# Modulated layer with gated recurrence, Fourier mixing and a feed-forward block

A Trainium2 kernel in Tile, and a series of changes to it. Each change is traced through the code, then its result is given.

The kernel holds activations as eight blocks of 128 partitions by `T` columns and works through a list of `Step` objects, each with matmuls (`pe`), an evacuation (`post`) and weight `pieces` that `advance` fetches and prepares ahead. For most products TensorE multiplies operands split into a high and a low F32R part; ScalarE and VectorE make the splits, evacuate PSUM and do most of the elementwise work. Most SBUF tiles come from two tags, `T` in `tp` with 33 slots and `L` in `lp` with 4 slots, while weights pass through `wraw` and `whl`; results needed later are spilled to DRAM tensors such as `sgb_d`, `gbob_d` and `p_d`. In each iteration the loop runs `pre` of the next step, then `advance`, `before`, `pe`, tasks taken from `bg` where the cost model or `live()` allows it, `post` and `after`. Data dependencies and slot releases between the tiles order the engines.

## The inputs

The reference program's inputs, by name, type and shape:

~~~text
x_prompt: float32 [1, 128, 1024]
x_sample: float32 [1, 1024, 1024]
state_lru: float32 [1, 1, 2, 1024]
c: float32 [1, 1024]
c_ctx: float32 [1024]
norm1_g: float32 [1, 1024]
norm2_g: float32 [1, 1024]
ada_w: float32 [1, 1024, 6144]
ada_b: float32 [1, 6144]
w_in: float32 [1, 1024, 4608]
b_in: float32 [1, 4608]
conv_w: float32 [1, 4, 1024]
conv_b: float32 [1, 1024]
lru_wa: float32 [1, 2, 4, 256, 256]
lru_ba: float32 [1, 2, 1024]
lru_wx: float32 [1, 2, 4, 256, 256]
lru_bx: float32 [1, 2, 1024]
lru_lambda: float32 [1, 2, 1024]
w_lru_out: float32 [1, 1024, 1024]
w_fnet_out: float32 [1, 512, 1024]
w_out: float32 [1, 1024, 1024]
ffn_w_in: float32 [1, 1024, 5632]
ffn_w_out: float32 [1, 2816, 1024]
final_g: float32 [1024]
~~~

## The kernel

This version passes the check below. Parts that the changes do not touch are left out, as marked.

~~~python
import math
import sys
from contextlib import ExitStack
import numpy as np
import concourse.bass as bass
import concourse.tile as tile
from concourse import mybir
from concourse._compat import with_exitstack
F32 = mybir.dt.float32
F32R = mybir.dt.float32r
AF = mybir.ActivationFunctionType
ALU = mybir.AluOpType
PSUM = bass.MemoryType.PSUM
DRAM = bass.MemoryType.DRAM
P = 128
D = 1024
KD = D // P
LAT = 1024
CTX = 128
T = LAT + CTX
CH = T // 3
H = T // 2
HC = H // 2
NPRE = 6
NW = 33
NC = 34
C2 = 2 * NC
NF = 8 * NW + NC
FF = 2816
NJ = FF // P
GRPS = [[0, 1]] + [list(range(s, s + 4)) for s in range(2, NJ, 4)]
EPS = 1e-6
NT = 33
MARGIN = 2.0
_VECS = [("n1g", 8), ("n2g", 8), ("fg", 8), ("b_in", 36), ("cw", 32), ("cb", 8), ("ba", 16), ("bx", 16),
         ("lam", 16), ("st", 16), ("ada_b", 48), ("c", 16)]
VOFF, NV = {}, 0
# ... lines 38 to 40 left out
def v3(ap):
    return ap.rearrange("p (c n) -> p c n", c=3)
class Step:
    def __init__(self, t, pe, post=None, pieces=(), pre=None, before=None, quiet=False):
        self.t, self.pe, self.post, self.pieces, self.pre, self.before = t, pe, post, list(pieces), pre, before
        self.quiet, self.after = quiet, None
        self.cap = 3 - max(1, len(self.pieces))
@with_exitstack
def kernel_body(ctx: ExitStack, tc: tile.TileContext, xT, vecs, cbc, bfb, ada1, ada2, w_in, w_xf, gatew,
# ... lines 50 to 52 left out
    cst = ctx.enter_context(tc.tile_pool(name="cst", bufs=1))
    lp = ctx.enter_context(tc.tile_pool(name="lp", bufs=4))
    tp = ctx.enter_context(tc.tile_pool(name="tp", bufs=NT))
    sm = ctx.enter_context(tc.tile_pool(name="sm", bufs=2))
    psa = ctx.enter_context(tc.tile_pool(name="psa", bufs=2, space=PSUM))
    dr = ctx.enter_context(tc.tile_pool(name="dr", bufs=1, space=DRAM))
    pools, open_pools = {}, {}
    def open_pool(key, *defs, **kw):
        for g in reversed(open_pools.pop(key, [])):
            g.__exit__(None, None, None)
        gs = [tc.tile_pool(name=n, bufs=b, reuse_waits="tile", **kw) for n, b in defs]
        for (n, _), g in zip(defs, gs):
            pools[n.rstrip("0123456789")] = g.__enter__()
        open_pools[key] = gs
    def close_pools():
        for key in list(open_pools):
            open_pool(key)
    scope = {"w": 0}
    def scope_w(n):
        scope["w"] = n
        open_pool("w", *([("wraw%d" % n, 4), ("who%d" % n, 5)] if n == 1 else [("wraw%d" % n, 3), ("whl%d" % n, 3)]))
# ... lines 74 to 77 left out
    def live():
        held[:] = [t for t in held if sys.getrefcount(t) > 3]
        return len(held)
    def TT(name, dt=F32, shape=(P, T)):
        t = tp.tile(list(shape), dt, name=name, tag="T")
        held.append(t)
        return t
    def LL(name, shape=(P, T)):
        return lp.tile(list(shape), F32, name=name, tag="L")
    def Z(name="z"):
        return pools["psz"].tile([P, 3, 512], F32, name=name, tag="z")
    def G(name="g"):
        return pools["psg"].tile([P, 2, 512], F32, name=name, tag="g")
    def A(name="a"):
        return psa.tile([P, 512], F32, name=name, tag="a")
    gelu_d = dr.tile([KD, P, T], F32, name="gelu_d")
    p_d = dr.tile([KD, P, T], F32, name="p_d")
    sga_d = dr.tile([KD, P, T], F32, name="sga_d")
    sgb_d = dr.tile([KD, P, T], F32, name="sgb_d")
    gbob_d = dr.tile([KD, P, T], F32, name="gbob_d")
    x2_d = dr.tile([KD, P, T], F32, name="x2_d")
    s_d = dr.tile([NJ, P, T], F32, name="s_d")
    vec = cst.tile([P, NV], F32, name="vec")
    nc_s.dma_start(vec[:], vecs)
    ident = cst.tile([P, P], F32, name="ident")
# ... lines 103 to 117 left out
    def V(name, i=0, n=1):
        return vec[:, VOFF[name] + i:VOFF[name] + i + n]
    ones = cst.tile([P, P], F32, name="ones")
    nc_v.memset(ones, 1.0)
    omean = cst.tile([P, 2], F32, name="omean")
    nc_v.memset(omean, 1.0 / D)
    epst = cst.tile([P, 1], F32, name="epst")
    nc_v.memset(epst, EPS)
    stt = cst.tile([P, 16], F32, name="stt")
    s1 = cst.tile([P, 2, 8], F32, name="s1")
    b1 = cst.tile([P, 2, 8], F32, name="b1")
    mods = cst.tile([P, 4, 2, 8], F32, name="mods")
    s2 = cst.tile([P, 2, 8], F32, name="s2")
    spn = cst.tile([P, 16], F32, name="spn")
    spp = cst.tile([P, 16], F32, name="spp")
    csil = cst.tile([P, 16], F32, name="csil")
    nc_a.activation(csil, V("c", 0, 16), AF.Silu)
    csil3 = csil[:].rearrange("p (k v) -> p k v", v=2)
    c4 = cst.tile([P, 8, 4], F32R, name="c4")
    nc_v.tensor_copy(c4[:, :, 0:2], csil3)
    nc_v.tensor_sub(c4[:, :, 2:4], csil3, c4[:, :, 0:2].bitcast(F32))
    b4 = cst.tile([P, 8, 4], F32R, name="b4")
    sel = cst.tile([4, 2], F32, name="sel")
    bz = cst.tile([P, 4, 2], F32, name="bz")
# ... lines 142 to 145 left out
        def __init__(self, dma, prep, scope):
            self.dma, self.prep, self.scope = dma, prep, scope
    def raw_tile():
        return pools["wraw"].tile([P, 1024], F32, name="wr", tag="wr")
# ... lines 150 to 158 left out
    def piece_prep(i):
# ... lines 160 to 163 left out
        h = pools["whl"].tile([P, 2, 1024], F32R, name="hl", tag="hl")
# ... lines 165 to 183 left out
    def weave():
        for f in woven.pop(0) if woven else ():
            f()
    def mm3(ps, hl, wk, ks, xhi, xlo, first, last):
        for k in ks:
# ... lines 189 to 192 left out
            for i, (w, xx) in enumerate(passes):
                for c in range(3):
                    nc_t.matmul(ps[:, c, :CH], w, xx[:, c * CH:(c + 1) * CH],
                                start=(k == first and i == 0), stop=(k == last and i == 2))
    def split(src, hi, lo, eng=None):
        (eng or nc_v.tensor_copy)(hi, src)
        nc_v.tensor_sub(lo, src, hi.bitcast(F32))
# ... lines 200 to 210 left out
    def stat_rsqrt(st, n):
        r = sm.tile([P, 18], F32, name="r", tag="r")
        nc_a.activation(r[:, :2 * n], st[:, :2 * n], AF.Sqrt, bias=epst[:])
        rr = sm.tile([P, 18], F32, name="rr", tag="rr")
        nc_v.reciprocal(rr[:, :2 * n], r[:, :2 * n])
        return rr
    def stat_sum(acc, lo, hi):
        return stat_rsqrt(stat_mean(acc, (lo, hi)), (hi - lo) // P)
    def stat_bcast(rr, dst, skip=None):
        for t, o in enumerate(dst):
            dg = sm.tile([P, P], F32, name="dg", tag="dg", bufs=3)
# ... lines 222 to 273 left out
    def to_row(ps, n):
        row = LL("row", (P, 512))
        nc_a.copy(row[:4, :n], ps[:4, :n])
        return row
# ... lines 278 to 310 left out
    bg = []
    def drain(n=0):
        while len(bg) > n:
            bg.pop(0)[0]()
# ... lines 315 to 321 left out
    def zstep(piece, post, m, hi=None, lo=None, free=False):
        box = {}
        def pe(hl):
            ps = Z()
            box["ps"] = ps
            mm3(ps, hl[0], lambda k: k, range(KD), hi or hhi, lo or hlo, 0, KD - 1)
            if free:
                (hi or hhi).clear()
                (lo or hlo).clear()
        return Step(11.75, pe, lambda: post(box["ps"], m), [piece])
# ... lines 332 to 337 left out
    def ada_dot(w, out):
        for v in range(2):
            nc_v.scalar_tensor_tensor(env["j"], w, 1.0, env["c"][v], op0=ALU.mult, op1=ALU.mult,
                                      accum_out=out[:, v:v + 1])
# ... lines 342 to 346 left out
    def ada_tasks():
        def load(n):
            t = LL("adar", (P, 1024))
            nc_s.dma_start(t[:], ada2[2 + n // 8, n % 8])
            env[n] = t
        def start():
            c_load()
            for v in range(2):
                nc_a.activation(env["c"][v], env["c"][v], AF.Silu)
            load(0)
            load(1)
        def dot(n):
            if n + 2 < 32:
                load(n + 2)
            ada_dot(env[n], mods[:, n // 8, :, n % 8])
            del env[n]
        def fin():
            for q in range(4):
                for v in range(2):
                    nc_v.tensor_add(mods[:, q, v, :], mods[:, q, v, :], V("ada_b", 16 + 8 * q, 8))
            for v in range(2):
                nc_v.scalar_tensor_tensor(s2[:, v, :], mods[:, 2, v, :], 1.0, V("n2g", 0, 8),
                                          op0=ALU.add, op1=ALU.mult)
            env.clear()
        return [(start, 4.8, 0)] + [((lambda n=n: dot(n)), 0, 2.6) for n in range(32)] + [(fin, 0, 1.0)]
# ... lines 372 to 426 left out
        def f_load():
            e["gel"] = LL("gelr")
            nc_s.dma_start(e["gel"][:], gelu_d[b])
        def f_exp(d):
            a[d] = TT(f"a{b}{d}")
            nc_a.activation(a[d], r[d], AF.Exp, scale=spn[:, 8 * d + b:8 * d + b + 1])
        def f_tanh(d):
            nc_a.activation(r[d], r[d], AF.Tanh, scale=spp[:, 8 * d + b:8 * d + b + 1])
        def f_ix(d):
            nc_v.tensor_mul(gi[d], gi[d], xc[b])
        def f_sq(d):
            sq[d] = TT(f"sq{b}{d}")
            (nc_p, nc_v)[d].tensor_mul(sq[d], a[d], a[d])
        def f_m2(d):
            nc_v.scalar_tensor_tensor(r[d], sq[d], 1.0, r[d], op0=ALU.add, op1=ALU.mult)
        def f_sqrt(d):
            nc_a.activation(r[d], r[d], AF.Sqrt)
# ... lines 444 to 451 left out
                def rv(t, lo, hi):
                    return t[:, lo:hi][:, ::-1]
# ... lines 454 to 458 left out
        def f_rec():
            nc_v.tensor_add(sq[0], sq[0], sq[1])
# ... lines 461 to 477 left out
    F = {}
# ... lines 479 to 516 left out
    def dft_a(ct):
        c0 = (ct % 2) * P
        def part(q):
            X = fx["X", ct // 2]
            if q == 0:
                fx["U", ct] = TT("u", shape=(P, 2, NW, 16))
            uv = fx["U", ct].rearrange("p c w r -> p c r w")
            ps = A()
            for e in range(2):
                i = 2 * q + e
                nc_t.matmul(ps[:, e * 4 * NW:(e + 1) * 4 * NW], X[i // 4][:, i % 4, c0:c0 + P],
                            fx["dc"][:, 0:4 * NW], start=True, stop=True)
            pv = ps[:, :8 * NW].rearrange("p (e c r w) -> p c e r w", e=2, c=2, r=2)
            for c in range(2):
                o = uv[:, c, 4 * q:4 * q + 4, :].rearrange("p (e r) w -> p e r w", e=2)
                (nc_v.tensor_copy if c else nc_a.copy)(o, pv[:, c])
            cost["A"] += 0.5
            cost["D"] += 0.5
        def ctx_part():
            X = fx["X", ct // 2]
# ... lines 537 to 543 left out
    def dft_b(ct):
        def part(q):
            pair, o = ct // 2, ct % 2
            u = fx["U", ct].rearrange("p c w r -> p c (w r)")
            dc = fx["dc"]
            if o == 0 and q < 2:
                fx["va", pair, q] = TT("va", shape=(P, 2, 4, P))
            n = 2 if q < 2 else 1
            m = P if q < 2 else 16
            dst = fx["va", pair, q] if q < 2 else fx["vb"][:, pair:pair + 1]
            ps = A()
            pv = ps.rearrange("p (e i n) -> p e i n", e=2, i=2)
            for e in range(n):
                j = 2 * q + e
                for i in range(2):
                    nc_t.matmul(pv[:m, e, i, :], u[:, i, P * j:P * j + m], dc[:, 132 + i * P:132 + (i + 1) * P],
                                start=True, stop=True)
            nc_a.copy(dst[:m, :, 0:2, o * 64:o * 64 + 64], pv[:m, :n, :, 0:64])
            nc_v.tensor_copy(dst[:m, :, 2:4, o * 62:o * 62 + 62], pv[:m, :n, :, 64:126])
            for i in range(2):
                nc_v.tensor_copy(dst[:m, :, 3 - i, 124 + 2 * o:126 + 2 * o], pv[:m, :n, i, 126:128])
            if q == 2:
                del fx["U", ct]
            cost["A"] += 0.5
            cost["D"] += 0.9
        return [lambda q=q: part(q) for q in range(3)]
    def dft_c(pair, odd):
        def grid_part():
            f = F[pair, odd] = LL("F", (P, 2, NF))
            dc = fx["dc"]
            re, im = (3, 2) if odd else (0, 1)
# ... lines 575 to 581 left out
            for h in range(2):
                (nc_v.tensor_copy if h else nc_a.copy)(
                    f[:, h, :8 * NW].rearrange("p (r w) -> p r w", w=NW)[:, :, 0:32].rearrange(
                        "p r (j w) -> p j r w", j=4), pv[:, h])
            cost["A"] += 0.5
            cost["D"] += 0.5
        def rest_part():
            f = F.pop((pair, odd))
            dc, dx, vb, uc = fx["dc"], fx["dx"], fx["vb"], fx["uc"]
            re, im = (3, 2) if odd else (0, 1)
# ... lines 592 to 599 left out
            else:
                seq = [(dc[:, 388 + 64 * (1 - t):516 + 64 * (1 - t)], uc[:, 2 * pair + t, :C2]) for t in range(2)]
            for i, (w, xx) in enumerate(seq):
                nc_t.matmul(o, w, xx, start=(i == 0), stop=(i == len(seq) - 1))
            for h in range(2):
# ... lines 605 to 607 left out
            if odd:
                for r in (0, 32, 64):
                    nc_s.dma_start(nyq["f"][r + 4 * pair:r + 4 * pair + 4], f[124:128])
            i = 2 * pair + odd
            fhi[i] = TT(f"fhi{i}", F32R, (P, 2, NF))
            flo[i] = TT(f"flo{i}", F32R, (P, 2, NF))
            split(f, fhi[i], flo[i], nc_a.copy)
            if odd:
                for q in range(2):
                    del fx["va", pair, q]
                if pair == 1:
                    fx.clear()
                    x_, r = nyq["x"], nyq.pop("f")
                    nc_a.copy(x_[:72], r[:72])
                    nc_v.tensor_sub(x_[32:40], r[32:40], x_[32:40].bitcast(F32))
            cost["A"] += 1.0
            cost["D"] += 1.5
        return [grid_part, rest_part]
    def nyq_before():
        nyq["x"] = TT("nqx", F32R, (P, 2, NF))
        nyq["f"] = TT("nqf", F32, (P, 2, NF))
        nc_p.memset(nyq["f"][:72], 0.0)
        r = LL("nqr", (P, 1024))
        nc_p.memset(r[:72], 0.0)
        for o in (0, 32, 64):
            nc_s.dma_start(r[o:o + 8], w_fnq)
        w = nyq["w"] = TT("nqw", F32R, (P, 1024))
        nc_a.copy(w[:72], r[:72])
        nc_v.tensor_sub(w[64:72], r[64:72], w[64:72].bitcast(F32))
        cost["A"] += 1.1
        cost["D"] += 1.2
    lbox = {}
    def load_l(key, src, new=None):
        t = (new or LL)("ld")
        nc_s.dma_start(t[:], src)
        lbox[key] = t
    ob_op = {}
    def ob_item(m):
        box = {}
        def dma():
            box["r"] = raw_tile()
            nc_s.dma_start(box["r"][:], w_fnet[m])
        def prep():
            if m % 2 == 0:
                ob_op[m // 2] = pools["whl"].tile([P, 2, 1024], F32R, name="hl", tag="hl")
            h, r = ob_op[m // 2], box.pop("r")
            s = LL("fe", (P, 512))
            nc_v.tensor_add(s[:, 0:256], r[:, 0:256], r[:, 256:512])
            nc_v.tensor_sub(s[:, 256:512], r[:, 512:768], r[:, 768:1024])
            o = slice((m % 2) * 512, (m % 2) * 512 + 512)
            nc_a.copy(h[:, 0, o], s)
            nc_v.tensor_sub(h[:, 1, o], s, h[:, 0, o].bitcast(F32))
            cost["A"] += 0.6
            cost["D"] += 1.6
            return h
        return Item(dma, prep, 0)
    def ob_steps(m):
        box = {}
        def part(odd, hl):
            w = ob_op[m // 2]
            ps = box["ps"]
            for k in range(2):
                for i, (we, x_) in enumerate(((0, fhi), (0, flo), (1, fhi))):
                    o = (m % 2) * 512 + odd * 256 + k * P
                    for c in range(2):
                        nc_t.matmul(ps[:, c, :NF], w[:, we, o:o + P], x_[2 * k + odd][:, c, :],
                                    start=(not odd and k == 0 and i == 0), stop=(odd == 1 and k == 1 and i == 2),
                                    skip_group_check=odd == 1)
        def pe_e(hl):
            box["ps"] = G()
            part(0, hl)
            for c in range(2):
                nc_t.matmul(box["ps"][:, c, :NF], nyq["w"][:72, m * P:(m + 1) * P], nyq["x"][:72, c, :], start=False,
                            stop=True)
        def post_e():
            box["e"] = TT("eb", shape=(P, 2, NF))
            nc_a.copy(box["e"], box["ps"][:, :2, :NF])
            cost["A"] += 0.8
        def pe_o(hl):
            part(1, hl)
            if m % 2 == 1:
                del ob_op[m // 2]
            if m == KD - 1:
                fhi.clear()
                flo.clear()
                nyq.clear()
        def post_o():
            g = TT("gbob")
            s = lbox.pop(("sgb", m))
            ps, eb = box["ps"], box["e"]
            half = lambda t: t[:, :LAT].rearrange("p (h r w) -> p h r w", h=2, w=64)
            rows = lambda t: t[:, :2, :8 * NW].rearrange("p h (r w) -> p h r w", w=NW)
            ctx_ = lambda t: t[:, :2, 8 * NW:NF]
            n = LAT + C2
            d = TT("df", shape=(P, 16 * NW + C2))
            nc_v.scalar_tensor_tensor(d[:, :16 * NW].rearrange("p (h n) -> p h n", h=2), eb[:, :, :8 * NW], 2.0,
                                      ps[:, :2, :8 * NW], op0=ALU.mult, op1=ALU.subtract)
            nc_v.scalar_tensor_tensor(d[:, 16 * NW:].rearrange("p (h n) -> p h n", h=2), ctx_(eb), 2.0, ctx_(ps),
                                      op0=ALU.mult, op1=ALU.subtract)
            for h in range(2):
                nc_v.tensor_mul(half(g)[:, h, :, 0:NW], rows(ps)[:, h], half(s)[:, h, :, 0:NW])
            nc_v.tensor_mul(g[:, LAT:n].rearrange("p (h n) -> p h n", h=2), ctx_(ps),
                            s[:, LAT:n].rearrange("p (h n) -> p h n", h=2))
            dv = d[:, :16 * NW].rearrange("p (r w) -> p r w", w=NW)[:, :, 1:32]
            grid = lambda t: t[:, :LAT].rearrange("p (r w) -> p r w", w=64)
            g3, s3 = grid(g), grid(s)
            nc_v.tensor_mul(g3[:, 15:0:-1, 63:32:-1], dv[:, 1:16, :], s3[:, 15:0:-1, 63:32:-1])
            nc_v.tensor_mul(g3[:, 0:1, 63:32:-1], dv[:, 0:1, :], s3[:, 0:1, 63:32:-1])
            k = CTX - C2
            nc_v.tensor_mul(g[:, n:][:, ::-1], d[:, 16 * NW + 1:16 * NW + 1 + k], s[:, n:][:, ::-1])
            nc_p.dma_start(gbob_d[m], g[:])
            cost["D"] += 3.2
            box.clear()
        return (Step(1.95, pe_e, post_e, [ob_item(m), ob_item(m + 1)] if m % 2 == 0 else []),
                Step(1.65, pe_o, post_o, pre=lambda: load_l(("sgb", m), sgb_d[m], TT)))
    phi, plo = [None] * KD, [None] * KD
    def p_tasks():
        def f(k):
            t = TT("pl")
            nc_s.dma_start(t[:], p_d[k])
            lbox["p", k] = t
        def g(k):
            if k + 1 < KD:
                f(k + 1)
            phi[k] = TT(f"phi{k}", F32R)
            plo[k] = TT(f"plo{k}", F32R)
            split(lbox.pop(("p", k)), phi[k], plo[k], nc_a.copy)
        return [((lambda: f(0)), 0, 0)] + [((lambda k=k: g(k)), 1.2, 1.4) for k in range(KD)]
    mx = [[None] * KD, [None] * KD]
    def oa_post(ps, m):
        s = lbox.pop(("sga", m))
        q = lbox.pop(("gbob", m))
        nc_v.tensor_mul(v3(s[:]), ps[:, :, :CH], v3(s[:]))
        nc_v.tensor_add(s, s, q)
        for h in range(2):
            sc = s[:, h * H:(h + 1) * H]
            t = mx[h][m] = TT("mx", F32R, (P, 2, H))
            nc_a.copy(t[:, 0], sc)
            nc_v.tensor_sub(t[:, 1], sc, t[:, 0].bitcast(F32))
        cost["D"] += 4.2
        cost["A"] += 1.4
    x2 = [None] * KD
    acc2 = {}
    def resid(dst, ps, gq, m, src, lo, hi):
        e = min(hi, LAT)
        nc_v.scalar_tensor_tensor(dst[:, lo:e], ps[:, :e - lo], mods[:, gq, 0, m:m + 1], src[:, lo:e],
                                  op0=ALU.mult, op1=ALU.add)
        if e < hi:
            nc_v.scalar_tensor_tensor(dst[:, e:hi], ps[:, e - lo:hi - lo], mods[:, gq, 1, m:m + 1], src[:, e:hi],
                                      op0=ALU.mult, op1=ALU.add)
    def resid2(dst, ps, gq, m, src):
        nc_v.scalar_tensor_tensor(dst[:, :768].rearrange("p (c n) -> p c n", c=2), ps[:, 0:2, :CH],
                                  mods[:, gq, 0, m:m + 1], src[:, :768].rearrange("p (c n) -> p c n", c=2),
                                  op0=ALU.mult, op1=ALU.add)
    def accum_sq(m, lo, hi, add, new=None):
        if lo not in acc2:
            if "a" not in acc2:
                acc2["a"] = LL("acc2")
            acc2[lo] = True
            nc_a.activation(acc2["a"][:, lo:hi], x2[m][:, lo:hi], AF.Square)
        else:
            s = (new or LL)("sq2", shape=(P, hi - lo))
            nc_a.activation(s, x2[m][:, lo:hi], AF.Square)
            add(acc2["a"][:, lo:hi], acc2["a"][:, lo:hi], s)
    def mm_half(ps, w, ks, xs, first=True, last=True):
        for i, k in enumerate(ks):
            xhi, xlo = xs(k)
            for j, (e, xx) in enumerate(((0, xhi), (0, xlo), (1, xhi))):
                for c in range(2):
                    nc_t.matmul(ps[:, c, :HC], w(e, k), xx[:, c * HC:(c + 1) * HC],
                                start=(first and i == 0 and j == 0), stop=(last and i == len(ks) - 1 and j == 2), skip_group_check=not first)
    def two(ap):
        return ap.rearrange("p (c n) -> p c n", c=2)
    def wo_step(m, half):
        box = {}
        lo = half * H
        def pe(hl):
            if half == 0:
                w = hl[0]
                if m >= 5:
                    lbox["wo", m] = w
            else:
                w = lbox.pop(("wo", m)) if m >= 5 else hl[0]
            ps = box["ps"] = G()
            mm_half(ps, lambda e, k: w[:, e, k * P:(k + 1) * P], range(KD), lambda k: (mx[half][k][:, 0], mx[half][k][:, 1]))
            if m == (4 if half else KD - 1):
                mx[half][:] = [None] * KD
                if half:
                    scope_w(1)
        def post():
            src = lbox.pop(("x", m, half))
            ps = box["ps"]
            if half == 0:
                x2[m] = TT(f"x2_{m}")
                nc_v.scalar_tensor_tensor(two(x2[m][:, :H]), ps[:, :, :HC], mods[:, 0, 0, m:m + 1], two(src[:, :H]),
                                          op0=ALU.mult, op1=ALU.add)
            else:
                e = LAT - H - HC
                for v, c, a, n in ((0, 0, 0, HC), (0, 1, 0, e), (1, 1, e, HC - e)):
                    o = c * HC + a
                    nc_v.scalar_tensor_tensor(x2[m][:, H + o:H + o + n], ps[:, c, a:a + n], mods[:, 0, v, m:m + 1],
                                              src[:, o:o + n], op0=ALU.mult, op1=ALU.add)
            nc_p.dma_start(x2_d[m][:, lo:lo + H], x2[m][:, lo:lo + H])
            accum_sq(m, lo, lo + H, nc_v.tensor_add)
            cost["D"] += 1.7
            cost["A"] += 0.8
        def pre():
            t = LL("ld", (P, H))
            nc_s.dma_start(t[:], xT[m][:, lo:lo + H])
            lbox["x", m, half] = t
        return Step(6.4, pe, post, [] if half and m >= 5 else [w_out[m]], pre=pre)
    bop, b22, thi, tlo = [None] * KD, [None] * 4, [None] * KD, [None] * KD
    nb = {}
    spans2 = (((0, H),), ((H, LAT), (LAT, T)))
    def norm2_sum(half):
        st = stat_mean(acc2["a"], *spans2[half])
        nb["rr"] = stat_rsqrt(st, 5)
# ... lines 825 to 837 left out
    def norm2_scale(k, half):
        for v, (s, bc) in enumerate(zip(spans2[half], nb["bc"])):
            o = x2[k][:, s[0]:s[1]]
            nc_v.scalar_tensor_tensor(o, o, s2[:, v, k:k + 1], bc[:, :s[1] - s[0]], op0=ALU.mult, op1=ALU.mult)
    def norm2_shift(k, half):
        for v, s in enumerate(spans2[half]):
            o = x2[k][:, s[0]:s[1]]
            nc_a.activation(o, o, AF.Identity, bias=mods[:, 1, v, k:k + 1])
    def norm2_tasks0():
        def f(k):
            norm2_scale(k, 0)
            t = bop[k] = TT("b1", F32R, (P, 2, H))
            o = x2[k][:, :H]
            nc_a.activation(t[:, 0], o, AF.Identity, bias=mods[:, 1, 0, k:k + 1])
            nc_v.scalar_tensor_tensor(t[:, 1], o, mods[:, 1, 0, k:k + 1], t[:, 0].bitcast(F32), op0=ALU.add,
                                      op1=ALU.subtract)
            norm2_shift(k, 0)
        return [((lambda k=k: f(k)), 1.6, 1.6) for k in (1, 5, 2, 6, 3, 7, 0, 4)]
    def norm2_tasks1():
        def f(q):
            for k in (q, q + 4):
                norm2_scale(k, 1)
                norm2_shift(k, 1)
            b12, b2 = x2[q][:, H:], x2[q + 4][:, H:]
            t = b22[q] = TT("b22", F32R, (P, 2, H))
            nc_a.copy(t[:, 0], b2)
            nc_v.tensor_sub(x2[q][:, :H], b12, x2[q][:, :H])
            nc_v.tensor_sub(b12, b2, b12)
            nc_v.tensor_sub(t[:, 1], b2, t[:, 0].bitcast(F32))
        def g(q):
            b2 = x2[q + 4][:, H:]
            nc_v.tensor_sub(b2, b2, x2[q][:, :H])
            nc_v.tensor_sub(x2[q + 4][:, :H], x2[q + 4][:, :H], b2)
            for k in (q, q + 4):
                thi[k] = TT("thi", F32R, (P, 2, H))
                tlo[k] = TT("tlo", F32R, (P, 2, H))
                split(two(x2[k][:]), thi[k], tlo[k][:], nc_a.copy)
                x2[k] = None
# ... lines 876 to 880 left out
        def f(k):
            if name == "B11":
                return bop[k][:, 0], bop[k][:, 1]
            if name == "B21":
                return bop[k + 4][:, 0], bop[k + 4][:, 1]
            if name == "B22":
                return b22[k][:, 0], b22[k][:, 1]
            q, c = {"T1": (k, 0), "T3": (k, 1), "T4": (k + 4, 0), "T2": (k + 4, 1)}[name]
            return thi[q][:, c], tlo[q][:, c]
# ... lines 890 to 895 left out
    def unit_items(j, rest):
        un = unit_of[j]
        ho = lambda: pools["who"].tile([P, 2, 512], F32R, name="ho", tag="ho")
        def load(both):
            un.a1 = raw_tile()
            nc_s.dma_start(un.a1[:], w_uv[j])
            if both:
                un.a2 = raw_tile()
                nc_s.dma_start(un.a2[:], w_uv[NJ + j])
        def parts(src):
            h = ho()
            nc_a.copy(h[:, 0], src)
# ... lines 908 to 949 left out
        def ps(grp):
            return getattr(un, grp)[:, :, :HC]
        def e1():
            un.w1 = W()
            nc_a.copy(two(un.w1[:, 0:H]), ps("al"))
            cost["A"] += 0.7
# ... lines 956 to 967 left out
        def e5():
            nc_v.tensor_add(two(un.w2[:, H:T]), ps("de"), two(un.w2[:, 0:H]))
            cost["D"] += 0.75
# ... lines 971 to 995 left out
    def s_load(j):
        t = LL("sld")
        nc_s.dma_start(t[:], s_d[j])
        fbox["u", j] = t
# ... lines 1000 to 1005 left out
    def fo_step(gi, m):
# ... lines 1007 to 1016 left out
        def post():
# ... lines 1018 to 1025 left out
            if m == KD - 1:
                for j in js:
                    del shi[j], slo[j]
        def pre():
            if gi == 0:
                x2[m] = TT(f"x2_{m}")
                nc_s.dma_start(x2[m][:], x2_d[m])
        return Step(1.47 * n, pe, post, [w_ff[gi - 1, m // 2] if n == 4 else w_ff2[m // 4]] if m % per == 0 else [],
                    pre=pre)
    SPANS = ((640, T), (0, CH), (CH, 640))
    def last_step(si, ms):
# ... lines 1037 to 1039 left out
        def pe(hl):
            if hl:
                fbox["w"] = [(t[:, 0], t[:, 1]) for t in hl]
                r = raw_tile()
                nc_s.dma_start(r[:], w_ff[len(GRPS) - 2, 3])
                wh, wl = TT("wh", F32R, (P, 1024)), TT("wl", F32R, (P, 1024))
                split(r, wh, wl, nc_a.copy)
                fbox["w"].append((wh, wl))
            ps = Z()
            box["ps"] = ps
            order = [(j, b, m) for j in js for b, m in enumerate(ms)]
            if si > 0:
                order = [(j, b, m) for b, m in enumerate(ms) for j in js]
            for j, b, m in order:
                if si == 2 and ms[0] == 3 and j == js[0] and m == ms[1]:
# ... lines 1055 to 1057 left out
                whi, wlo = w[0][:, o * P:(o + 1) * P], w[1][:, o * P:(o + 1) * P]
                for i, (ww, xx) in enumerate(((whi, shi[j]), (whi, slo[j]), (wlo, shi[j]))):
                    nc_t.matmul(ps[:, b, :hi - lo], ww, xx[:, lo:hi], start=(j == js[0] and i == 0),
                                stop=(j == js[-1] and i == 2))
        def post():
            for b, m in enumerate(ms):
                resid(x2[m], box["ps"][:, b, :], 3, m, x2[m], lo, hi)
            for m in ms:
                accum_sq(m, lo, hi, nc_v.tensor_add if (si == 2 and m > 5) or (si == 1 and m > 5) else nc_p.tensor_add, TT)
        return Step(0.0, pe, post, [w_ff[len(GRPS) - 2, q] for q in range(3)] if si == 0 and ms[0] == 0 else [])
    def final_bcast(si):
        lo, hi = SPANS[si]
# ... lines 1070 to 1072 left out
    def final_out(si, groups=((0,), (1,), (2,), (3,), (4,), (5,), (6,), (7,)), bc=None):
        lo, hi = SPANS[si]
        bc = nb["bc"] if bc is None else bc
        for ks in groups:
            t = TT("yt", shape=(P, len(ks), hi - lo))
            for i, k in enumerate(ks):
                nc_v.scalar_tensor_tensor(t[:, i], x2[k][:, lo:hi], V("fg", k), bc[:, :hi - lo], op0=ALU.mult,
                                          op1=ALU.mult)
            nc_s.dma_start(y_out[ks[0]:ks[-1] + 1, :, lo:hi].rearrange("k p n -> p k n"), t[:])
    steps = []
    for m in range(KD):
        steps.append(zstep(w_in[8 + m], yr_post, m))
    gbp = zpost_sigmoid_spill(sgb_d, 28)
    gap = zpost_sigmoid_spill(sga_d, 20)
    gs = [zstep(w_in[28 + m], gbp, m) for m in range(KD)] + [zstep(w_in[20 + m], gap, m, free=m == KD - 1) for m in range(KD)]
    def g():
        return gs.pop(0)
    steps += [g() for _ in range(3)]
    for hd in range(4):
        steps.append(zstep(w_in[2 * hd], xr_post, 2 * hd))
        steps.append(zstep(w_in[2 * hd + 1], xr_post, 2 * hd + 1))
        steps.append(g())
        steps.extend(gate_steps(2 * hd))
        steps.append(g())
        steps.extend(gate_steps(2 * hd + 1))
    xf0, xf1 = xf_step(0), xf_step(1)
    da = [dft_a(ct) for ct in range(4)]
    db = [dft_b(ct) for ct in range(4)]
    dc = [[dft_c(pair, odd) for odd in range(2)] for pair in range(2)]
    one = lambda fs: [[f] for f in fs]
    steps += [xf0, g(), xf1]
    xf1.before = lambda: woven.extend(one(da[0] + da[1][:4]))
    tail = gs[:]
    gs.clear()
    tail[0].before = lambda: woven.extend([[da[1][4], db[0][0]]] + one(db[0][1:] + db[1] + da[2][:2]))
    tail[1].before = lambda: (nyq_before(), woven.extend(one(da[2][2:4]) + [[da[2][4], da[3][0]]] + one(da[3][1:4])
                                                         + [[da[3][4], dc[0][0][0]], [dc[0][0][1]]]))
    tail[2].before = lambda: woven.extend(one(dc[0][1] + db[2] + db[3]))
    tail[3].before = lambda: woven.extend(one(dc[1][0] + dc[1][1]))
    steps += tail
    ob = [ob_steps(m) for m in range(KD)]
    ob[0][0].before = lambda: (open_pool("z", ("psg0", 3), space=PSUM), drain())
    pt = [f for f, _, _ in p_tasks()]
    ob[5][0].after = pt[0]
    for m in range(KD):
        ob[m][0].cap = 2
        if m > 4:
            ob[m][1].after = pt[m - 4]
    steps.append(ob[0][0])
    for m in range(1, KD):
        steps += [ob[m][0], ob[m - 1][1]]
    steps.append(ob[-1][1])
    oa = []
    for m in range(KD):
        s = zstep(w_lru[m], oa_post, m, phi, plo, m == KD - 1)
        s.pre = lambda m=m: (load_l(("sga", m), sga_d[m]), load_l(("gbob", m), gbob_d[m]))
        oa.append(s)
    oa[0].before = lambda: ([f() for f in pt[4:]], open_pool("z", ("psz1", 2), space=PSUM))
    steps += oa
    wo1 = [wo_step(m, 0) for m in range(KD)]
    wo1[0].before = lambda: open_pool("z", ("psg1", 3), space=PSUM)
    wo1[6].cap, wo1[7].cap = 1, 0
    steps += wo1
    wo2 = [wo_step(m, 1) for m in (7, 6, 5, 0, 1, 2, 3, 4)]
    wo2[0].cap, wo2[1].cap = 0, 1
    wo2[1].before = lambda: norm2_sum(0)
    p1 = wo2[1].pe
    wo2[1].pe = lambda hl: (p1(hl), norm2_bcast(0))
    wo2[2].before = lambda: (bg.extend(norm2_tasks0()), drain(7))
    for q, n in ((3, 5), (4, 4), (5, 3), (6, 2), (7, 0)):
        wo2[q].before = lambda n=n: drain(n)
    for q in wo2:
        q.quiet = True
    steps += wo2
    pu = [unit_steps(j, None, (lambda: TT("w1")) if j > 1 else (lambda: LL("w1"))) for j in range(NPRE)]
    order = [(0, 1), (1, 1), (0, 2), (1, 2), (2, 1), (3, 1), (2, 2), (4, 1), (3, 2), (5, 1), (4, 2), (5, 2)]
    pre_items = {}
    for i, (j, n) in enumerate(order):
        st = pu[j][f"P{n}"]
        st.quiet = True
        if i == 0:
            q0 = st.pe
            st.pe = lambda hl, p=q0: (p(hl), norm2_sum(1))
        elif i == 1:
            q0 = st.pe
            st.pe = lambda hl, p=q0: (p(hl), norm2_bcast(1))
            st.after = lambda: bg.extend(norm2_tasks1())
        elif i < 10:
            st.before = lambda n=9 - i: drain(n)
        steps.append(st)
    steps[-1].before = drain
    for j in range(NJ):
        us = unit_steps(j, j < NPRE, lambda: TT("w1"))
        if j == NJ - 1:
# ... lines 1167 to 1173 left out
            def last_p3(hl):
                p3(hl)
                b22[:] = [None] * 4
                hl.clear()
                hls.clear()
                scope_w(2)
                advance(state["prep"] + 2, state["prep"] + 1)
# ... lines 1181 to 1185 left out
        steps += us.values()
    for gi, js in enumerate(GRPS):
        if gi + 1 < len(GRPS):
            for m in range(KD):
                steps.append(fo_step(gi, m))
            if gi == 0:
                steps[-KD].before = lambda: open_pool("z", ("psz2", 2), space=PSUM)
            continue
        for si in range(3):
            ss = [last_step(si, ms) for ms in ((0, 1, 2), (3, 4, 5), (6, 7))]
            if si == 0:
                ss[0].before = acc2.clear
            elif si == 1:
                ss[1].before = lambda: nb.update(rr=stat_sum(acc2["a"], *SPANS[0]))
                q1 = ss[1].pe
                ss[1].pe = lambda hl, p1=q1: (p1(hl), final_bcast(0))
                ss[2].before = lambda: final_out(0)
            else:
                q1 = ss[1].pe
                ss[1].pe = lambda hl, p1=q1: (p1(hl), final_bcast(1))
                ss[2].before = lambda: final_out(1, [(0, 1), (2, 3)])
            steps += ss
    ends = []
    for s in steps:
        pieces.extend(s.pieces)
        ends.append(len(pieces))
    past = False
    for q in pieces:
        past = past or isinstance(q, Item) and q.scope == 1
        scopes.append(q.scope if isinstance(q, Item) else 2 if past else 0)
    advance(2, 0)
    nc_v.tensor_add(sel, ident[:4, 0:2], ident[:4, 2:4])
    ada_load(1)
    x_load(0, 1)
    zz = [None] * 4
    accs = {}
    def square(k):
        if k == 0:
            accs["a"] = LL("acc")
            nc_a.activation(accs["a"], x[0], AF.Square)
        else:
            sq = LL("sq")
            nc_a.activation(sq, x[k], AF.Square)
            (nc_p if k < 6 else nc_v).tensor_add(accs["a"], accs["a"], sq)
    def bias_row(q0):
        ps = A("bw")
# ... lines 1232 to 1239 left out
    def bias_cols(q0, row):
        tr = to_cols(row, 256)
        for q in (q0, q0 + 1):
            nc_v.tensor_scalar(bz[:, q, :], tr[:, 2 * (q - q0):2 * (q - q0) + 2], V("b_in", 8 + q), None, op0=ALU.add)
    def block_out(q, t):
        for v, sl in enumerate((slice(0, LAT), slice(LAT, T))):
            nc_a.activation(t[:, sl], t[:, sl], AF.Gelu_apprx_tanh, bias=bz[:, q, v:v + 1])
        nc_p.dma_start(gelu_d[q], t[:])
# ... lines 1248 to 1274 left out
    advance(4, 3)
    st = stat_mean(accs["a"], (0, T))
    zc = []
    for q in range(2):
        zc.append(TT("zc"))
        nc_a.copy(v3(zc[q][:]), zz[q][:, :, :CH])
    rr = stat_rsqrt(st, 9)
    row = bias_row(0)
# ... lines 1283 to 1287 left out
    for c in range(3):
        a = A("bc")
        stat_bcast(rr[:, 6 * c:6 * c + 6], [a[:, t * P:(t + 1) * P] for t in range(3)])
        nc_a.copy(bct[:, c * CH:(c + 1) * CH], a[:, :CH])
        blocks((2, c + 1))
    def conv(k):
        xshi[k] = xslo[k] = None
        make_h(k)
        x[k] = None
    def xn(k):
        if k < KD:
            nc_v.tensor_mul(x[k], x[k], bct)
    xn(0)
    xn(1)
    advance(5, 4)
    for k in range(KD):
        blocks((3, k))
        if k < 4:
            blocks((2, k + 4))
        xn(k + 2)
        conv(k)
        if k == 3:
            row = bias_row(2)
            zc.append(TT("zc"))
            nc_v.tensor_mul(v3(zc[2][:]), zz[2][:, :, :CH], v3(bct[:]))
            del hls[2]
            zz[2] = None
            advance(7, 6)
        if k == 5:
            bias_cols(2, row)
    zc.append(TT("zc"))
    nc_v.tensor_mul(v3(zc[3][:]), zz[3][:, :, :CH], v3(bct[:]))
    for q in range(2):
        nc_v.tensor_mul(zc[q], zc[q], bct)
    for q in range(4):
        block_out(q, zc[q])
    zc.clear()
    zz.clear()
    accs.clear()
    del hls[3], bct, rr, st, row
    bg.append((softplus, 0, 5.0))
    bg.extend(ada_tasks())
    tP = 0.0
    cost["A"] = cost["D"] = 10.0
    for i in range(4, len(steps)):
        s = steps[i]
        if i + 1 < len(steps) and steps[i + 1].pre is not None and not getattr(steps[i + 1], "pd", False):
            steps[i + 1].pd = True
            steps[i + 1].pre()
        prep_to = ends[i] + s.cap
        advance(prep_to + (5 if scope["w"] == 1 else 2), prep_to)
        if s.before is not None:
            s.before()
        hl = [hls[q] for q in range(ends[i] - len(s.pieces), ends[i])]
        s.pe(hl)
        for q in list(hls):
            if q < ends[i]:
                del hls[q]
        del hl
        cost["A"] = max(cost["A"], tP)
        cost["D"] = max(cost["D"], tP)
        tP += s.t
        while bg and ((not s.quiet and max(cost["A"], cost["D"]) < tP - MARGIN) or live() > NT - 4):
            f, ca, cd = bg.pop(0)
            f()
            cost["A"] += ca
# ... lines 1354 to 1356 left out
        if s.post is not None:
            s.post()
        if s.after is not None:
            s.after()
        steps[i] = None
    nc_p.dma_start(st_out, stt[:])
# ... lines 1363 to 1370 left out
def _dft(n):
    j = np.arange(n)
    th = 2.0 * np.pi * ((j[:, None] * j[None, :]) % n) / n
    return np.cos(th), -np.sin(th)
# ... lines 1375 to 1387 left out
def _blocks(w):
    k, n = w.shape
    return w.reshape(k // P, P, n // P, P).transpose(2, 1, 0, 3).reshape(n // P, P, k)
def _cols(v):
    v = np.asarray(v).reshape(-1, P)
    return v.T
def kernel(**inputs):
# ... lines 1395 to 1417 left out
    parts = [[rows(lambda o: wn[o:o + 32], q, 0) for q in range(2)],
             [rows(lambda o: np.concatenate([zero, wn[o + 63:o + 32:-1]]), q, 0) for q in range(2)],
             [rows(lambda o: wn[o + 1:o + 32], q, 4) for q in range(2)],
             [rows(lambda o: wn[o + 63:o + 32:-1], q, 4) for q in range(2)]]
    w_fnet = np.concatenate([_blocks(np.concatenate(p)) for p in parts], axis=2)
    w_fnq = wn[32::64]
    wf = g["ffn_w_out"][0]
# ... lines 1425 to 1427 left out
    arrs = {
        "xT": xT, "vecs": vecs, "cbc": c2, "bfb": g["b_in"][0][2048:2560].reshape(1, 512), "ada1": ada1, "ada2": ada2,
        "w_in": _blocks(w_in), "w_xf": w_xf, "gatew": gatew, "w_lru": _blocks(g["w_lru_out"][0]), "w_fnet": w_fnet, "w_fnq": w_fnq,
        "w_out": _blocks(g["w_out"][0]), "w_uv": _blocks(g["ffn_w_in"][0]), "w_ff": w_ff, "w_ff2": w_ff2,
        "dftc": dftc, "dftx": dftx, "ident": ident,
# ... lines 1433 to 1435 left out
    for name, a in arrs.items():
        a = np.ascontiguousarray(a)
        arrays[f"in_{name}_dram"] = a
        args.append(nc.dram_tensor(f"in_{name}_dram", a.shape, _mybir.dt.from_np(a.dtype), kind="ExternalInput").ap())
    for i, shape in enumerate([(KD, P, T), (P, 16)]):
        args.append(nc.dram_tensor(f"out_{i}_dram", shape, F32, kind="ExternalOutput").ap())
# ... lines 1442 to 1449 left out
~~~

## The check

Each version is built for the chip and then run in the instruction-level simulator with its race detector on. The run must end, and the outputs must be finite and agree with the reference within bounds. A version can fail by a data race (a PSUM bank conflict among them), a semaphore race, a deadlock, NaN or inf, wrong values, a read of memory that it has not written, or a refusal by the build. The simulator fills memory that was never written with NaN and refuses most reads of bytes that still belong to an earlier tile. Tile gives a tile its slot at its first write; tiles of one tag take their slots in the order in which the code first writes them, while other ready work may be reordered; a deadlock over slots is found when the kernel is built.

## Change 1, to the kernel above

~~~diff
--- before.py
+++ after.py
@@ -637,8 +637,8 @@
         cost["A"] += 1.1
         cost["D"] += 1.2
     lbox = {}
-    def load_l(key, src, new=None):
-        t = (new or LL)("ld")
+    def load_l(key, src):
+        t = LL("ld")
         nc_s.dma_start(t[:], src)
         lbox[key] = t
     ob_op = {}
@@ -719,11 +719,11 @@
             cost["D"] += 3.2
             box.clear()
         return (Step(1.95, pe_e, post_e, [ob_item(m), ob_item(m + 1)] if m % 2 == 0 else []),
-                Step(1.65, pe_o, post_o, pre=lambda: load_l(("sgb", m), sgb_d[m], TT)))
+                Step(1.65, pe_o, post_o, pre=lambda: load_l(("sgb", m), sgb_d[m])))
     phi, plo = [None] * KD, [None] * KD
     def p_tasks():
         def f(k):
-            t = TT("pl")
+            t = LL("pl")
             nc_s.dma_start(t[:], p_d[k])
             lbox["p", k] = t
         def g(k):
@@ -1111,13 +1111,9 @@
     tail[3].before = lambda: woven.extend(one(dc[1][0] + dc[1][1]))
     steps += tail
     ob = [ob_steps(m) for m in range(KD)]
-    ob[0][0].before = lambda: (open_pool("z", ("psg0", 3), space=PSUM), drain())
-    pt = [f for f, _, _ in p_tasks()]
-    ob[5][0].after = pt[0]
+    ob[0][0].before = lambda: (open_pool("z", ("psg0", 3), space=PSUM), bg.extend(p_tasks()))
     for m in range(KD):
         ob[m][0].cap = 2
-        if m > 4:
-            ob[m][1].after = pt[m - 4]
     steps.append(ob[0][0])
     for m in range(1, KD):
         steps += [ob[m][0], ob[m - 1][1]]
@@ -1127,7 +1123,7 @@
         s = zstep(w_lru[m], oa_post, m, phi, plo, m == KD - 1)
         s.pre = lambda m=m: (load_l(("sga", m), sga_d[m]), load_l(("gbob", m), gbob_d[m]))
         oa.append(s)
-    oa[0].before = lambda: ([f() for f in pt[4:]], open_pool("z", ("psz1", 2), space=PSUM))
+    oa[0].before = lambda: (drain(), open_pool("z", ("psz1", 2), space=PSUM))
     steps += oa
     wo1 = [wo_step(m, 0) for m in range(KD)]
     wo1[0].before = lambda: open_pool("z", ("psg1", 3), space=PSUM)
@@ -1323,7 +1319,6 @@
         block_out(q, zc[q])
     zc.clear()
     zz.clear()
-    accs.clear()
     del hls[3], bct, rr, st, row
     bg.append((softplus, 0, 5.0))
     bg.extend(ada_tasks())
~~~

This change moves the `sgb_d` and `p_d` loads into the `L` tag, queues `p_tasks` on `bg` until a drain before `oa[0]`, and drops `accs.clear()`. Two things are to be checked: whether each `pl` load gets an `L` slot without waiting on `sga` or `gbob` tiles that `oa_post` frees, and whether the `T` slots cover `phi` and `plo` beside `fhi` and `flo`.

`p_tasks` yields nine tasks, and `g(k)` begins with `f(k + 1)`. Before `tP += s.t` both costs are raised to `tP`; an `ob` step adds 1.95 or 1.65, so the test against `tP - MARGIN`, with `MARGIN = 2.0`, is false on every one. `live() > NT - 4` needs 30 tiles, while these steps keep eight `fhi` and `flo`, two of `nyq` and a few of their own. The tasks stay queued until `drain()`.

`oa[0].pre` ran one iteration earlier, and `oa[1].pre` runs at the top of the iteration of `oa[0]`. Their four `ld` tiles fill all four `L` slots before `drain()` asks for the first `pl`. `oa_post` frees the first two, but it reads the sums of `oa[0].pe`, which read every `phi` and `plo`, which `split` makes from the `pl` tiles. `pl` waits for `ld`, `ld` for `oa_post`, `oa_post` for `pl`.

In `T`, the last `pe_o` has already cleared `fhi` and `flo`, so 16 tiles for `phi` and `plo` fit in 33. The circle in `L` stops the build.

Verdict: it deadlocks.

Result: the version deadlocked.

~~~text
DeadlockException: Deadlock detected!
Tile pl_5679 (needed by I-5680, InstDMACopy from kernel.py::727) is waiting for a slot of tag 'L' of pool 'lp' (bufs=4); all of that tag's slots are held by ld_5643, ld_5645, ld_5670, ld_5672.
If the tiles on a line above must be live at the same time, raise bufs= for their tag or give some of them another tag.
  line 1437, in kernel: with _tile.TileContext(nc) as tc:
~~~

## Change 2, to the kernel above

~~~diff
--- before.py
+++ after.py
@@ -719,7 +719,7 @@
             cost["D"] += 3.2
             box.clear()
         return (Step(1.95, pe_e, post_e, [ob_item(m), ob_item(m + 1)] if m % 2 == 0 else []),
-                Step(1.65, pe_o, post_o, pre=lambda: load_l(("sgb", m), sgb_d[m], TT)))
+                Step(1.65, pe_o, post_o, pre=lambda: load_l(("sgb", m), sgb_d[m])))
     phi, plo = [None] * KD, [None] * KD
     def p_tasks():
         def f(k):
~~~

This change loads each `sgb_d` block into a tile of tag `L` in `lp` instead of one of tag `T`. Two things are to be checked: whether the four `L` slots serve the `sgb`, `fe`, `sga` and `gbob` tiles in written order without a circular wait, and whether each `sgb` tile keeps its slot until `post_o` has read it.

`pre` of the next step runs first in an iteration, so `sgb` of block m is loaded one step before `ob[m][1]`. For blocks 0 to 5 only the two `fe` tiles of a coming pair can be written to `L` in between, which makes three of four slots; for block 6 it is the `sgb` of block 7. A `fe` tile also needs its `hl` tile: with three `whl` slots, pair p + 1, prepared in `ob[2p][0]`, takes the slot of pair p - 2, last read in `ob[2p - 3][1]`, an earlier step. No `fe` waits on a later `post_o`.

After `sgb` of block 7 come `sga` and `gbob` of blocks 0 and 1, five tiles in written order. The fifth takes the slot that `post_o` of block 7 gives back, and that `post_o` needs nothing from `oa`. The `pl` loads stay in `T`.

Each `sgb` tile stands in `lbox` until `lbox.pop(("sgb", m))`, and all its reads are the `tensor_mul` lines of `post_o`. A slot is released only when every access to its tile is done, so a later `L` tile waits and cannot overwrite it.

Verdict: it passes the check.

Result: the version passed the check.

## Change 3, on top of change 2

~~~diff
--- before.py
+++ after.py
@@ -637,28 +637,30 @@
         cost["A"] += 1.1
         cost["D"] += 1.2
     lbox = {}
-    def load_l(key, src, new=None):
-        t = (new or LL)("ld")
+    def load_l(key, src):
+        t = LL("ld")
         nc_s.dma_start(t[:], src)
         lbox[key] = t
     ob_op = {}
     def ob_item(m):
         box = {}
         def dma():
-            box["r"] = raw_tile()
-            nc_s.dma_start(box["r"][:], w_fnet[m])
+            box["r"] = []
+            for i in range(2):
+                r = raw_tile()
+                nc_s.dma_start(r[:], w_fnet[m + i])
+                box["r"].append(r)
         def prep():
-            if m % 2 == 0:
-                ob_op[m // 2] = pools["whl"].tile([P, 2, 1024], F32R, name="hl", tag="hl")
-            h, r = ob_op[m // 2], box.pop("r")
-            s = LL("fe", (P, 512))
-            nc_v.tensor_add(s[:, 0:256], r[:, 0:256], r[:, 256:512])
-            nc_v.tensor_sub(s[:, 256:512], r[:, 512:768], r[:, 768:1024])
-            o = slice((m % 2) * 512, (m % 2) * 512 + 512)
-            nc_a.copy(h[:, 0, o], s)
-            nc_v.tensor_sub(h[:, 1, o], s, h[:, 0, o].bitcast(F32))
-            cost["A"] += 0.6
-            cost["D"] += 1.6
+            h = pools["whl"].tile([P, 2, 1024], F32R, name="hl", tag="hl")
+            s = LL("fe", (P, 1024))
+            for i, r in enumerate(box["r"]):
+                nc_v.tensor_add(s[:, 512 * i:512 * i + 256], r[:, 0:256], r[:, 256:512])
+                nc_v.tensor_sub(s[:, 512 * i + 256:512 * i + 512], r[:, 512:768], r[:, 768:1024])
+            box.clear()
+            nc_a.copy(h[:, 0], s)
+            nc_v.tensor_sub(h[:, 1], s, h[:, 0].bitcast(F32))
+            cost["A"] += 1.1
+            cost["D"] += 3.0
             return h
         return Item(dma, prep, 0)
     def ob_steps(m):
@@ -674,6 +676,8 @@
                                     start=(not odd and k == 0 and i == 0), stop=(odd == 1 and k == 1 and i == 2),
                                     skip_group_check=odd == 1)
         def pe_e(hl):
+            if m % 2 == 0:
+                ob_op[m // 2] = hl[0]
             box["ps"] = G()
             part(0, hl)
             for c in range(2):
@@ -718,12 +722,12 @@
             nc_p.dma_start(gbob_d[m], g[:])
             cost["D"] += 3.2
             box.clear()
-        return (Step(1.95, pe_e, post_e, [ob_item(m), ob_item(m + 1)] if m % 2 == 0 else []),
+        return (Step(1.95, pe_e, post_e, [ob_item(m)] if m % 2 == 0 else []),
                 Step(1.65, pe_o, post_o, pre=lambda: load_l(("sgb", m), sgb_d[m])))
     phi, plo = [None] * KD, [None] * KD
     def p_tasks():
         def f(k):
-            t = TT("pl")
+            t = LL("pl")
             nc_s.dma_start(t[:], p_d[k])
             lbox["p", k] = t
         def g(k):
@@ -1113,11 +1117,10 @@
     ob = [ob_steps(m) for m in range(KD)]
     ob[0][0].before = lambda: (open_pool("z", ("psg0", 3), space=PSUM), drain())
     pt = [f for f, _, _ in p_tasks()]
-    ob[5][0].after = pt[0]
+    ob[0][0].after = pt[0]
     for m in range(KD):
         ob[m][0].cap = 2
-        if m > 4:
-            ob[m][1].after = pt[m - 4]
+        ob[m][1].after = pt[m + 1]
     steps.append(ob[0][0])
     for m in range(1, KD):
         steps += [ob[m][0], ob[m - 1][1]]
@@ -1127,7 +1130,7 @@
         s = zstep(w_lru[m], oa_post, m, phi, plo, m == KD - 1)
         s.pre = lambda m=m: (load_l(("sga", m), sga_d[m]), load_l(("gbob", m), gbob_d[m]))
         oa.append(s)
-    oa[0].before = lambda: ([f() for f in pt[4:]], open_pool("z", ("psz1", 2), space=PSUM))
+    oa[0].before = lambda: (drain(), open_pool("z", ("psz1", 2), space=PSUM))
     steps += oa
     wo1 = [wo_step(m, 0) for m in range(KD)]
     wo1[0].before = lambda: open_pool("z", ("psg1", 3), space=PSUM)
@@ -1323,7 +1326,6 @@
         block_out(q, zc[q])
     zc.clear()
     zz.clear()
-    accs.clear()
     del hls[3], bct, rr, st, row
     bg.append((softplus, 0, 5.0))
     bg.extend(ada_tasks())
~~~

This change has one `ob_item` fetch and split two `w_fnet` blocks, moves the `p_d` loads to tag `L` and spreads them from `ob[0][0]` on, and drops `accs.clear()`. Two things are to be checked: whether the three `wraw` slots serve two raw tiles per item without a circular wait, and whether the `L` slots suffice for `pl`, `ld` and `fe` while `accs` keeps its tile.

`wraw` has three slots, and `advance` receives `prep_to + 2`, so loads run two items ahead of preparation. An `ob_item` now takes two raw tiles. `tail[0]` loads those of `ob_item(0)`; in `tail[1]`, with `cap` 2, the bound reaches `ob_item(2)`. Its first tile takes the remaining slot, and its second finds all three held. `prep` of `ob_item(0)` is written only in `tail[2]`.

Behind that load on the sync queue stand the three `w_fnq` loads of `nyq_before`; the Trainium skill's DMA page puts a wait on the issuing sequencer, before dispatch. So `nc_a.copy(w[:72], r[:72])` and the `tensor_sub` after it never start. `tc.manual_schedule()`, in a line left out, keeps the instructions of each engine in written order, so the copies out of `da[2][2]` and `da[2][3]`, which the code writes after them, stay behind. Their tiles fill `psa`, and the next `a` tile stops TensorE. `prep`, behind the same `tensor_sub`, never frees a raw tile, which closes the circle.

`L` would suffice: `pl`, `sgb` and one `fe` overlap, at the end `pl` and `sgb` of block 7 with `sga` and `gbob` of block 0, and `accs["a"]` has no access after `stat_mean`.

Verdict: it deadlocks.

Result: the version deadlocked.

~~~text
DeadlockException: Deadlock detected!
Tile a_4864 (needed by I-4865, InstMatmult from kernel.py::538) is waiting for a slot of tag 'a' (without tag= or offset=, a tile's tag is its name) of pool 'psa' (bufs=2); all of that tag's slots are held by a_4836, a_4850.
Tile wr_4822 (needed by I-4823, InstDMACopy from kernel.py::651) is waiting for a slot of tag 'wr' (without tag= or offset=, a tile's tag is its name) of pool 'wraw0' (bufs=3); all of that tag's slots are held by wr_4671, wr_4673, wr_4820.
If the tiles on a line above must be live at the same time, raise bufs= for their tag or give some of them another tag.
  line 1444, in kernel: with _tile.TileContext(nc) as tc:
~~~

## Change 4, to the kernel above

This one passes the check and is taken as given; later changes start from it.

~~~diff
--- before.py
+++ after.py
@@ -1111,13 +1111,9 @@
     tail[3].before = lambda: woven.extend(one(dc[1][0] + dc[1][1]))
     steps += tail
     ob = [ob_steps(m) for m in range(KD)]
-    ob[0][0].before = lambda: (open_pool("z", ("psg0", 3), space=PSUM), drain())
-    pt = [f for f, _, _ in p_tasks()]
-    ob[5][0].after = pt[0]
+    ob[0][0].before = lambda: (open_pool("z", ("psg0", 3), space=PSUM), bg.extend(p_tasks()))
     for m in range(KD):
         ob[m][0].cap = 2
-        if m > 4:
-            ob[m][1].after = pt[m - 4]
     steps.append(ob[0][0])
     for m in range(1, KD):
         steps += [ob[m][0], ob[m - 1][1]]
@@ -1127,7 +1123,7 @@
         s = zstep(w_lru[m], oa_post, m, phi, plo, m == KD - 1)
         s.pre = lambda m=m: (load_l(("sga", m), sga_d[m]), load_l(("gbob", m), gbob_d[m]))
         oa.append(s)
-    oa[0].before = lambda: ([f() for f in pt[4:]], open_pool("z", ("psz1", 2), space=PSUM))
+    oa[0].before = lambda: (drain(), open_pool("z", ("psz1", 2), space=PSUM))
     steps += oa
     wo1 = [wo_step(m, 0) for m in range(KD)]
     wo1[0].before = lambda: open_pool("z", ("psg1", 3), space=PSUM)
@@ -1323,7 +1319,6 @@
         block_out(q, zc[q])
     zc.clear()
     zz.clear()
-    accs.clear()
     del hls[3], bct, rr, st, row
     bg.append((softplus, 0, 5.0))
     bg.extend(ada_tasks())
~~~

## Change 5, on top of change 4

~~~diff
--- before.py
+++ after.py
@@ -637,8 +637,8 @@
         cost["A"] += 1.1
         cost["D"] += 1.2
     lbox = {}
-    def load_l(key, src, new=None):
-        t = (new or LL)("ld")
+    def load_l(key, src):
+        t = LL("ld")
         nc_s.dma_start(t[:], src)
         lbox[key] = t
     ob_op = {}
@@ -674,7 +674,9 @@
                                     start=(not odd and k == 0 and i == 0), stop=(odd == 1 and k == 1 and i == 2),
                                     skip_group_check=odd == 1)
         def pe_e(hl):
-            box["ps"] = G()
+            if m % 2 == 0:
+                ob_op[m // 2] = hl[0]
+            box["ps"] = Z()
             part(0, hl)
             for c in range(2):
                 nc_t.matmul(box["ps"][:, c, :NF], nyq["w"][:72, m * P:(m + 1) * P], nyq["x"][:72, c, :], start=False,
@@ -718,12 +720,12 @@
             nc_p.dma_start(gbob_d[m], g[:])
             cost["D"] += 3.2
             box.clear()
-        return (Step(1.95, pe_e, post_e, [ob_item(m), ob_item(m + 1)] if m % 2 == 0 else []),
-                Step(1.65, pe_o, post_o, pre=lambda: load_l(("sgb", m), sgb_d[m], TT)))
+        return (Step(1.95, pe_e, post_e, [ob_item(m)] if m % 2 == 0 else []),
+                Step(1.65, pe_o, post_o, pre=lambda: load_l(("sgb", m), sgb_d[m])))
     phi, plo = [None] * KD, [None] * KD
     def p_tasks():
         def f(k):
-            t = TT("pl")
+            t = LL("pl")
             nc_s.dma_start(t[:], p_d[k])
             lbox["p", k] = t
         def g(k):
@@ -1111,9 +1113,7 @@
     tail[3].before = lambda: woven.extend(one(dc[1][0] + dc[1][1]))
     steps += tail
     ob = [ob_steps(m) for m in range(KD)]
-    ob[0][0].before = lambda: (open_pool("z", ("psg0", 3), space=PSUM), bg.extend(p_tasks()))
-    for m in range(KD):
-        ob[m][0].cap = 2
+    ob[0][0].before = lambda: bg.extend(p_tasks())
     steps.append(ob[0][0])
     for m in range(1, KD):
         steps += [ob[m][0], ob[m - 1][1]]
@@ -1123,7 +1123,7 @@
         s = zstep(w_lru[m], oa_post, m, phi, plo, m == KD - 1)
         s.pre = lambda m=m: (load_l(("sga", m), sga_d[m]), load_l(("gbob", m), gbob_d[m]))
         oa.append(s)
-    oa[0].before = lambda: (drain(), open_pool("z", ("psz1", 2), space=PSUM))
+    oa[0].before = drain
     steps += oa
     wo1 = [wo_step(m, 0) for m in range(KD)]
     wo1[0].before = lambda: open_pool("z", ("psg1", 3), space=PSUM)
~~~

This change lists one `ob_item` per pair of blocks, accumulates in `Z()` tiles instead of a `psg0` pool, and moves the `sgb_d` and `p_d` loads to tag `L`. Two things are to be checked: whether both halves of `ob_op[m // 2]` are written before `part` reads them, and whether each `pl` load gets an `L` slot without waiting on tiles that `oa_post` frees.

Now only the `ob_item` of even m is listed, while `dma` still loads one block, `w_fnet[m]`, and `prep` writes `o = slice((m % 2) * 512, (m % 2) * 512 + 512)`, columns 0 to 511. `part` for odd m reads from column 512 on, which nothing writes. That is a second fault: odd blocks of `w_fnet` are never loaded. A deadlock over slots is found when the kernel is built, so this read is never reached.

The `pl` loads sit in `bg`. On `ob` steps, `t` 1.95 and 1.65 against `MARGIN = 2.0`, costs raised to the old `tP` keep the first pop clause false, and the few `T` tiles in use stay under the second. They wait for `oa[0].before = drain`. By then `oa[0].pre` and `oa[1].pre` have each written two `ld` tiles, four of four `L` slots. The first pair is freed by `oa_post` after `oa[0].pe`; that reads all of `phi` and `plo`, which need the `pl` tiles. The first `pl` waits on `ld`, and `ld` waits on `pl`.

Verdict: it deadlocks.

Result: the version deadlocked.

~~~text
DeadlockException: Deadlock detected!
Tile pl_5647 (needed by I-5648, InstDMACopy from kernel.py::729) is waiting for a slot of tag 'L' of pool 'lp' (bufs=4); all of that tag's slots are held by ld_5611, ld_5613, ld_5638, ld_5640.
If the tiles on a line above must be live at the same time, raise bufs= for their tag or give some of them another tag.
  line 1437, in kernel: with _tile.TileContext(nc) as tc:
~~~

## Change 6, on top of change 4

~~~diff
--- before.py
+++ after.py
@@ -637,8 +637,8 @@
         cost["A"] += 1.1
         cost["D"] += 1.2
     lbox = {}
-    def load_l(key, src, new=None):
-        t = (new or LL)("ld")
+    def load_l(key, src):
+        t = LL("ld")
         nc_s.dma_start(t[:], src)
         lbox[key] = t
     ob_op = {}
@@ -674,6 +674,8 @@
                                     start=(not odd and k == 0 and i == 0), stop=(odd == 1 and k == 1 and i == 2),
                                     skip_group_check=odd == 1)
         def pe_e(hl):
+            if m % 2 == 0:
+                ob_op[m // 2] = hl[0]
             box["ps"] = G()
             part(0, hl)
             for c in range(2):
@@ -718,12 +720,12 @@
             nc_p.dma_start(gbob_d[m], g[:])
             cost["D"] += 3.2
             box.clear()
-        return (Step(1.95, pe_e, post_e, [ob_item(m), ob_item(m + 1)] if m % 2 == 0 else []),
-                Step(1.65, pe_o, post_o, pre=lambda: load_l(("sgb", m), sgb_d[m], TT)))
+        return (Step(1.95, pe_e, post_e, [ob_item(m)] if m % 2 == 0 else []),
+                Step(1.65, pe_o, post_o, pre=lambda: load_l(("sgb", m), sgb_d[m])))
     phi, plo = [None] * KD, [None] * KD
     def p_tasks():
         def f(k):
-            t = TT("pl")
+            t = LL("pl")
             nc_s.dma_start(t[:], p_d[k])
             lbox["p", k] = t
         def g(k):
@@ -1113,7 +1115,7 @@
     ob = [ob_steps(m) for m in range(KD)]
     ob[0][0].before = lambda: (open_pool("z", ("psg0", 3), space=PSUM), bg.extend(p_tasks()))
     for m in range(KD):
-        ob[m][0].cap = 2
+        ob[m][0].cap = 1
     steps.append(ob[0][0])
     for m in range(1, KD):
         steps += [ob[m][0], ob[m - 1][1]]
~~~

This change lists one `ob_item` per pair of blocks, takes `ob_op` from `hl[0]`, sets `cap` to 1, and loads `sgb_d` and `p_d` into tag `L`. Two things are to be checked: whether the `pl` loads drained before `oa[0]` get `L` slots without waiting on `oa_post`, and whether every column of `ob_op[m // 2]` that `part` reads for odd `m` has been written.

`oa[0].pre` runs in the iteration of the last `ob` step, and `oa[1].pre` at the top of that of `oa[0]`, ahead of `before`. Each writes `sga` and `gbob`, so four `ld` tiles hold the four `L` slots when `drain()` starts. The tasks are still queued: costs are raised to `tP`, an `ob` step adds less than `MARGIN`, and the eight `fhi` and `flo`, two `nyq` and few block tiles do not reach `NT - 4`.

`f` now calls `LL("pl")`, a fifth `L` tile. A slot returns when `oa_post` of block 0 has read its `sga` and `gbob`. That needs `oa[0].pe`, whose matmuls read `phi` and `plo` for every k, and `split` fills those from the `pl` tiles. Every member waits for the next, with no free slot; `cap` 1 changes only how far ahead weights are loaded and prepared.

The second place is faulty too. One item per pair loads only the even block, and `prep` writes columns 0 to 511, while `part` for odd m reads from 512. The build stops over slots first, before that read can run.

Verdict: it deadlocks.

Result: the version deadlocked.

~~~text
DeadlockException: Deadlock detected!
Tile pl_5651 (needed by I-5652, InstDMACopy from kernel.py::729) is waiting for a slot of tag 'L' of pool 'lp' (bufs=4); all of that tag's slots are held by ld_5615, ld_5617, ld_5642, ld_5644.
If the tiles on a line above must be live at the same time, raise bufs= for their tag or give some of them another tag.
  line 1439, in kernel: with _tile.TileContext(nc) as tc:
~~~

## Change 7, on top of change 4

~~~diff
--- before.py
+++ after.py
@@ -637,8 +637,8 @@
         cost["A"] += 1.1
         cost["D"] += 1.2
     lbox = {}
-    def load_l(key, src, new=None):
-        t = (new or LL)("ld")
+    def load_l(key, src):
+        t = LL("ld")
         nc_s.dma_start(t[:], src)
         lbox[key] = t
     ob_op = {}
@@ -719,7 +719,7 @@
             cost["D"] += 3.2
             box.clear()
         return (Step(1.95, pe_e, post_e, [ob_item(m), ob_item(m + 1)] if m % 2 == 0 else []),
-                Step(1.65, pe_o, post_o, pre=lambda: load_l(("sgb", m), sgb_d[m], TT)))
+                Step(1.65, pe_o, post_o, pre=lambda: load_l(("sgb", m), sgb_d[m])))
     phi, plo = [None] * KD, [None] * KD
     def p_tasks():
         def f(k):
~~~

This change loads each `sgb_d` block into a tile of tag `L` and removes the `new` argument of `load_l`, leaving the `pl` loads in tag `T`. Two things are to be checked: whether the `L` slots left beside `accs["a"]` serve `ld` and `fe` without a circular wait, and whether the `pl` loads drained before `oa[0]` can proceed when `sga` and `gbob` loads come first.

The last read of `accs["a"]` is in `stat_mean`, and a slot is held by accesses, so its staying in the dictionary takes no slot. `sgb` of block m is loaded in the step before `ob[m][1]`, and up to block 6 at most two `fe` tiles or the next `sgb` are written in between: three of four. Each `fe` fills an `hl` tile whose slot was last read by matmuls of an earlier step, since three `whl` slots serve pairs in turn. `post_o` of block m needs a pair whose `fe` tiles came before its `sgb`. No wait points forward.

At the end `sgb` of block 7 is followed by `sga` and `gbob` of block 0, then of block 1, before `drain()`. The fifth of these takes the slot of that `sgb` once `post_o` has read it, and `post_o` uses only `ob` results, so all four loads proceed. The `pl` loads then take `T` slots through `TT("pl")`: 16 `phi` and `plo` plus two `pl` make 18 of 33. `oa_post` may keep its four `ld` tiles until `oa[0].pe` has run.

Verdict: it passes the check.

Result: the version passed the check.
